# A change to a kernel

A Trainium2 kernel in Tile for eight cores. Each change is traced through the code before it is run; then its result is given, and at the end why.

## The inputs

From the reference program:

~~~python
D_MODEL = 1024
BATCH = 1
SEQ = 2048
DEPTH = 1
MIX_WIDTH = D_MODEL
HG_WIDTH = MIX_WIDTH // 2
HG_HEAD_DIM = 128
HG_HEADS = HG_WIDTH // HG_HEAD_DIM
HG_EXPAND = 128
HG_FDIM = HG_HEADS * HG_EXPAND
HG_CHUNK = 64
ATT_WIDTH = MIX_WIDTH - HG_WIDTH
ATT_HEAD_DIM = 64
ATT_HEADS = ATT_WIDTH // ATT_HEAD_DIM
DILATED_PAIRS = ((128, 1), (512, 4), (2048, 16))
ATT_BLOCK = 128
D_FF = ((8 * D_MODEL + 3 * 256 - 1) // (3 * 256)) * 256
RMS_EPS = 1e-6
IN_SIZES = (HG_FDIM, HG_FDIM, HG_WIDTH, HG_WIDTH, ATT_WIDTH, ATT_WIDTH, ATT_WIDTH)
IN_WIDTH = HG_FDIM * 2 + HG_WIDTH * 2 + ATT_WIDTH * 3
kernel_name = 'hybrid_hgrn2_dilated_attn_adaln_block'
_first_inputs = setup_float32
_narrow_inputs = setup_float32
_drawn_inputs = setup_float32
def setup_float32(seed: int = 0) -> dict:
    key = jax.random.key(0)
    ks = jax.random.split(key, 14)
    def nrm(k, shape, scale):
        return jax.random.normal(k, shape, jnp.float32) * scale
    return {
        'x': nrm(ks[0], (BATCH, SEQ, D_MODEL), 1.0),
        'c': nrm(ks[1], (BATCH, D_MODEL), 1.0),
        'w_ada': nrm(ks[2], (DEPTH, D_MODEL, 6 * D_MODEL), D_MODEL ** -0.5),
        'b_ada': nrm(ks[3], (DEPTH, 6 * D_MODEL), 0.01),
        'norm1_g': 1.0 + nrm(ks[4], (DEPTH, D_MODEL), 0.01),
        'w_in': nrm(ks[5], (DEPTH, D_MODEL, IN_WIDTH), D_MODEL ** -0.5),
        'hg_lb_logits': nrm(ks[6], (DEPTH + 1, HG_FDIM), 0.1),
        'hg_onorm_g': 1.0 + nrm(ks[7], (DEPTH, HG_HEAD_DIM), 0.01),
        'att_onorm_g': 1.0 + nrm(ks[8], (DEPTH, ATT_WIDTH), 0.01),
        'w_out': nrm(ks[9], (DEPTH, MIX_WIDTH, D_MODEL), MIX_WIDTH ** -0.5),
        'norm2_g': 1.0 + nrm(ks[10], (DEPTH, D_MODEL), 0.01),
        'w_gate_up': nrm(ks[11], (DEPTH, D_MODEL, 2 * D_FF), D_MODEL ** -0.5),
        'w_down': nrm(ks[12], (DEPTH, D_FF, D_MODEL), D_FF ** -0.5),
        'final_g': 1.0 + nrm(ks[13], (D_MODEL,), 0.01),
    }
def setup_float32(seed=0):
    import zlib
    import numpy as np
    out = dict(_first_inputs(seed))
    spreads = {}
    factors = {'b_ada': 3.473,
     'norm1_g': 8.0,
     'hg_lb_logits': 8.0,
     'hg_onorm_g': 8.0,
     'att_onorm_g': 8.0,
     'norm2_g': 8.0,
     'final_g': 5.576}
    for name, (base, spread) in spreads.items():
        noise = np.random.default_rng([zlib.crc32(name.encode()), seed]).standard_normal(out[name].shape)
        drawn = base * np.exp(spread * noise) if base else spread * noise
        out[name] = jnp.asarray(drawn.astype(out[name].dtype))
    for name, factor in factors.items():
        out[name] = (out[name] * factor).astype(out[name].dtype)
    return out
def setup_float32(seed=0):
    out = dict(_narrow_inputs(seed))
    wider = {'hg_onorm_g': 4.74, 'att_onorm_g': 12.0, 'norm2_g': 5.31, 'final_g': 6.38}
    for name, times in wider.items():
        mean = out[name].mean()
        out[name] = (mean + times * (out[name] - mean)).astype(out[name].dtype)
    return out
def setup_float32(seed=0):
    import zlib
    import numpy as np
    out = dict(_drawn_inputs(seed))
    spreads = {}
    factors = {}
    for name, (base, spread) in spreads.items():
        noise = np.random.default_rng([zlib.crc32(name.encode()), seed]).standard_normal(out[name].shape)
        drawn = base * np.exp(spread * noise) if base else spread * noise
        out[name] = jnp.asarray(drawn.astype(out[name].dtype))
    for name, factor in factors.items():
        out[name] = (out[name] * factor).astype(out[name].dtype)
    return out
def setup_inputs():
    return {k: jnp.asarray(v).astype(jnp.bfloat16) for k, v in setup_float32(0).items()}
~~~

## The kernel

This version passes the check below. Parts that the changes do not touch are left out, as marked.

~~~python
import numpy as np
import ml_dtypes
import concourse.bass as bass
from concourse import mybir
F32 = mybir.dt.float32
BF = mybir.dt.bfloat16
ACT = mybir.ActivationFunctionType
ALU = mybir.AluOpType
AX = mybir.AxisListType
GROUPS = [list(range(8))]
EPS = 1e-6
NEG = -1.0e30
def input_shard_spec():
    a = ("core_a", "core_b", "hbm")
    return {
        "x": (None, a, None),
        "c": (None, a),
        "w_ada": (None, a, None),
    }
def _np_consts():
    i = np.arange(128)
    prev = np.where(i[None, :] >= i[:, None], 0.0, NEG)
    self_ = np.where(i[None, :] <= i[:, None], 0.0, NEG)
    m256 = np.concatenate([prev, self_, prev, self_], 1)
    m128 = np.concatenate([self_] * 4, 1)
    selfT, nextT = self_.T, prev.T
    t256 = np.concatenate([selfT, nextT, selfT, nextT], 1)
    t128 = np.concatenate([selfT] * 4, 1)
    masks = np.concatenate([m256, m128, t256, t128], 1)
    s, t = i[:, None], i[None, :]
    base = ((s // 16 == t // 16) & (s <= t)).astype(np.float32)
    lv = []
    for L in (128, 64, 32):
        tt = np.array([n * L + L // 2 + j for n in range(128 // L) for j in range(L // 2)])[None, :]
        lv.append(((s // L == tt // L) & (s % L < L // 2)).astype(np.float32))
    hg = np.concatenate([base] + lv, 1)
    nmask = (i[:, None] // 32 == np.arange(4)[None, :]).astype(np.float32)
    sel32 = (i[:, None] % 32 == np.arange(32)[None, :]).astype(np.float32)
    out = np.concatenate([np.eye(128), masks, hg, nmask, sel32], 1)
    return out.astype(ml_dtypes.bfloat16)
def kernel(tc, ins, outs):
    nc = tc.nc
    out = outs[0]
    V, S, G, T = nc.vector, nc.scalar, nc.gpsimd, nc.tensor
    ctab = nc.inline_tensor(_np_consts(), name="ctab")
    from contextlib import ExitStack
    with ExitStack() as es:
        cst = es.enter_context(tc.sbuf_pool(name="cst", bufs=1))
# ... lines 49 to 51 left out
        def pa(shape=(128, 512), dt=F32):
            return psA.tile(list(shape), dt, tag="a", name="pa")
        def pb(shape=(128, 512), dt=F32):
            return psB.tile(list(shape), dt, tag="b", name="pb")
        cT = cst.tile([128, 1], BF, name="cT")
        nc.scalar.dma_start(out=cT[:], in_=ins["c"][0, :].rearrange("(p o) -> p o", o=1), allow_slow_non_contiguous=True)
        wadu = wa.tile([128, 2048], BF, tag="w", name="wadu")
        nc.sync.dma_start(out=wadu[:], in_=ins["w_ada"][0, :, 0:2048])
        ident_t = cst.tile([128, 128], BF, name="ident")
        ident = ident_t[:]
        nc.scalar.dma_start(out=ident, in_=ctab[:, 0:128])
        xr = cst.tile([128, 2, 1024], BF, name="xr")
        nc.sync.dma_start(out=xr[:], in_=ins["x"][0, :, :].rearrange("(j p) d -> p j d", p=128))
        stk = cst.tile([80, 128], BF, name="stk")
# ... lines 66 to 70 left out
        NST = r0 + 8
        SYNC = mybir.DependencyInfo(mybir.DependencyClass.Sync, mybir.DependencyReason.DATA)
        stream = []
        def wdma(out, in_, after=None):
            d = nc.sync.dma_start(out=out, in_=in_).ins
            if len(stream) >= 2:
                tc.add_manual_dep(d, stream[-2].name, SYNC)
            if after is not None:
                tc.add_manual_dep(d, after.name, SYNC)
            stream.append(d)
        def load_in(m, after=None):
            w = wa.tile([128, 8, 512], BF, tag="w", name="win")
            for a in range(2):
                wdma(w[:, a * 4:a * 4 + 4, :], ins["w_in"][0, a * 512:(a + 1) * 512, m * 512:(m + 1) * 512].rearrange("(k p) n -> p k n", p=128), after)
            return w
        def load_wout(i):
            w = wa.tile([128, 4, 1024], BF, tag="w", name="wo")
            for a in range(2):
                wdma(w[:, a * 2:a * 2 + 2, :], ins["w_out"][0, i * 512 + a * 256:i * 512 + (a + 1) * 256, :].rearrange("(k p) n -> p k n", p=128))
            return w
        def load_gu(i):
            w = wa.tile([128, 8, 512], BF, tag="w", name="gu")
            for a in range(2):
                wdma(w[:, :, a * 256:(a + 1) * 256], ins["w_gate_up"][0, :, a * 2816 + i * 256:a * 2816 + (i + 1) * 256].rearrange("(k p) n -> p k n", p=128))
            return w
        def load_dn(i):
            w = wa.tile([128, 4, 1024], BF, tag="w", name="dn")
            for a in range(2 if i < 5 else 1):
                wdma(w[:, a * 2:a * 2 + 2, :], ins["w_down"][0, i * 512 + a * 256:i * 512 + (a + 1) * 256, :].rearrange("(k p) n -> p k n", p=128))
            return w
        NCT = 2048 + 320 + 4 + 32
        ct = cst.tile([128, NCT], BF, name="ct")
        win = {}
        win[1] = load_in(1)
        m256, m128, t256, t128 = (ct[:, i * 512:(i + 1) * 512] for i in range(4))
        hgbase = ct[:, 2048:2176]
        hglv = [ct[:, 2176 + 64 * i:2240 + 64 * i] for i in range(3)]
        nmask = ct[:, 2368:2372]
        sel32 = ct[:, 2372:2404]
        cs = cst.tile([128, 1], F32, name="cs")
        S.activation(cs[:], cT[:], ACT.Sigmoid)
        ca = cst.tile([128, 1], BF, name="ca")
        V.tensor_tensor(ca[:], cs[:], cT[:], op=ALU.mult)
        eps = cst.tile([128, 1], F32, name="eps")
        V.memset(eps[:], EPS)
        mhalf = cst.tile([128, 2], F32, name="mhalf")
        V.memset(mhalf[:], -0.5)
        ones_t = cst.tile([128, 128], BF, name="ones")
        ones = ones_t[:]
        V.memset(ones, 1.0)
        ss = cst.tile([128, 2], F32, name="ss")
        junk = wa.tile([128, 2, 1024], F32, tag="w", name="junk")
        S.activation(junk[:, 0, :], xr[:, 0, :], ACT.Square, accum_out=ss[:, 0:1])
        S.activation(junk[:, 1, :], xr[:, 1, :], ACT.Square, accum_out=ss[:, 1:2])
        rr = cst.tile([128, 2], F32, name="rr")
# ... lines 126 to 130 left out
        mp1 = cst.tile([128, 16], F32, name="mp1")
        mp1i = V.tensor_copy(mp1[:], pm[:]).ins
        mg1 = cst.tile([128, 8, 16], F32, name="mg1")
        with tc.collective(replica_groups=GROUPS, shared_outs=[mg1[:]], sems=1) as cc:
            (rs,) = cc.sems
            n = cc.remote_dma_broadcast_einops(mg1[:], mp1[:], remote_sem=rs, repeat="R p f -> S p R f")
            cc.wait_inc(rs, n, acquire=[mg1[:]])
        for m in (2, 0):
            win[m] = load_in(m, mp1i)
# ... lines 140 to 144 left out
        cols = cst.tile([128, 80], F32, name="cols")
        V.tensor_copy(cols[:, 0:NST], pst[:, 0:NST])
        modv = cst.tile([128, 48], F32, name="modv")
        V.tensor_reduce(modv[:, 0:16], mg1[:].rearrange("p r f -> p f r"), axis=AX.X, op=ALU.add)
        V.tensor_tensor(modv[:, 0:16], modv[:, 0:16], cols[:, 0:16], op=ALU.add)
        A1 = cst.tile([128, 8], F32, name="A1")
        V.scalar_tensor_tensor(A1[:], modv[:, 8:16], 1.0, cols[:, 48:56], op0=ALU.add, op1=ALU.mult)
        xn = cst.tile([128, 2, 1024], BF, tag="xn", name="xn")
        for j in range(2):
            V.tensor_scalar(xn[:, j, :], xr[:, j, :], rr[:, j:j + 1], None, op0=ALU.mult)
        hT = cst.tile([128, 8, 258], BF, tag="hT", name="hT")[:, :, 0:256]
# ... lines 156 to 159 left out
        for kt in range(8):
# ... lines 161 to 165 left out
        mx = mx_es.enter_context(tc.sbuf_pool(name="mx", bufs=1, side="left"))
        def proj(m, pair):
            p = pa((128, 2, 256))
            for a in range(2):
                o = (pair * 2 + a) * 128
                for kt in range(8):
                    T.matmul(p[:, a, :], lhsT=win[m][:, kt, o:o + 128], rhs=hT[:, kt, :], start=(kt == 0), stop=(kt == 7))
            return p
        def f4(nm):
            return mx.tile([128, 1040], F32, tag="f4", bufs=5, name=nm)[:, 0:1024]
        def h2(nm):
            return mx.tile([128, 1024], BF, tag="h2", bufs=4, name=nm)
        l1 = cst.tile([128, 4], F32, name="l1")
        V.tensor_tensor(l1[:], cols[:, 69:73], cols[:, 73:77], op=ALU.subtract)
        lb = cst.tile([128, 4], F32, name="lb")
        S.activation(lb[:], l1[:], ACT.Sigmoid)
        olb = cst.tile([128, 4], F32, name="olb")
        V.tensor_scalar(olb[:], lb[:], -1.0, 1.0, op0=ALU.mult, op1=ALU.add)
        nolb = cst.tile([128, 4], F32, name="nolb")
        V.tensor_scalar(nolb[:], lb[:], -1.0, None, op0=ALU.add)
        ongh = cst.tile([128, 1], F32, name="ongh")
        V.tensor_scalar(ongh[:], cols[:, 68:69], 0.5, None, op0=ALU.mult)
        smask = mx.tile([128, 1024], BF, name="smask")
        V.memset(smask[:], 1.0)
        V.memset(smask[:].rearrange("p (c t) -> p c t", t=128)[:, :, 0:1], 0.0)
        qkv = mx.tile([128, 3, 8, 256], BF, name="qkv")
        V.memset(qkv[64:128, 0:2, :, :], 0.0)
        V.memset(qkv[64:65, 1, :, :], 1.0)
        zz = mx.tile([128, 512], BF, name="zz")
        V.memset(zz[:], 0.0)
        sgf = f4("sgf")
        for pair in range(2):
            p = proj(1, pair)
            S.activation(sgf[:, pair * 512:(pair + 1) * 512], p[:].rearrange("p a b -> p (a b)"), ACT.Sigmoid)
        bb = f4("bb")
        for h in range(4):
            S.activation(bb[:, h * 256:(h + 1) * 256], sgf[:, h * 256:(h + 1) * 256], ACT.Ln, scale=olb[:, h:h + 1], bias=lb[:, h:h + 1])
        kk = mx.tile([128, 1024], BF, name="kk")
# ... lines 204 to 207 left out
        Vh = mx.tile([128, 2, 512], BF, name="Vh")
        for j in range(2):
# ... lines 210 to 212 left out
            S.activation(Vh[:, j, :], p[:], ACT.Copy, scale=0.5)
        def vh(c):
            return Vh[:, c % 2, (c // 2) * 128:(c // 2 + 1) * 128]
        D = f4("D")
        D3 = D[:].rearrange("p (c t) -> p c t", t=128)
        G.tensor_tensor(D3, b3[:, :, 127:128].to_broadcast([128, 8, 128]), b3, op=ALU.subtract)
        E = h2("E")
# ... lines 220 to 222 left out
        kdT = mx.tile([128, 8, 128], BF, name="kdT")
# ... lines 224 to 227 left out
        ssend = mx.tile([128, 1040], F32, tag="f4", bufs=5, name="ssend")[:].rearrange("p (s f) -> p s f", s=8)
        for a in range(2):
            S.activation(ssend[:, :, 128:130].rearrange("p (h a) j -> p a h j", a=2)[:, a], b3[:, :, 127].rearrange("p (h j) -> p h j", j=2), ACT.Exp)
        for c2 in range(2):
# ... lines 232 to 243 left out
        srec = mx.tile([128, 1040], F32, tag="f4", bufs=5, name="srec")[:].rearrange("p (s f) -> p s f", s=8)
        with tc.collective(replica_groups=GROUPS, shared_outs=[srec], sems=1) as cc:
            (rs,) = cc.sems
            n = cc.remote_dma_broadcast_einops(srec, ssend, remote_sem=rs, rearrange="R P S F -> S P R F")
            cc.wait_inc(rs, n, acquire=[srec])
        qs = mx.tile([128, 1024], BF, name="qs")
        gs = mx.tile([128, 1024], BF, name="gs")
        def silu2(m, dst):
            for pair in range(2):
                p = proj(m, pair)
                pf = p[:].rearrange("p a b -> p (a b)")
                sg = mx.tile([128, 512], F32, tag="sg", bufs=2, name="sg")
                S.activation(sg[:], pf, ACT.Tanh, scale=0.5)
                V.scalar_tensor_tensor(dst[:, pair * 512:(pair + 1) * 512], sg[:], 1.0, pf, op0=ALU.add, op1=ALU.mult)
        silu2(0, qs)
        wadv = wa.tile([128, 4096], BF, tag="w", name="wadv")
        for a in range(2):
            wdma(wadv[:, a * 2048:(a + 1) * 2048], ins["w_ada"][0, :, 2048 + a * 2048:4096 + a * 2048])
        wout = [load_wout(i) for i in range(2)]
        gu = [load_gu(i) for i in range(11)]
        qsend = mx.tile([128, 8, 3, 256], BF, tag="q12", name="qsend")[0:64]
        for ci in range(3):
            for pair in range(2):
                p = proj(4 + ci, pair)
                sc_ = 0.125 if ci == 0 else 1.0
                S.activation(qsend[:, 4 * pair:4 * pair + 4:2, ci, :], p[0:64, :, :], ACT.Copy, scale=sc_)
                V.tensor_scalar(qsend[:, 4 * pair + 1:4 * pair + 4:2, ci, :], p[64:128, :, :], sc_, None, op0=ALU.mult)
        with tc.collective(replica_groups=GROUPS, shared_outs=[qkv[0:64]], sems=1) as cc:
            (rs,) = cc.sems
            n = cc.remote_dma_broadcast_einops(qkv[0:64], qsend, remote_sem=rs, rearrange="R P S J F -> S P J R F")
            cc.wait_inc(rs, n, acquire=[qkv[0:64]])
        St = f4("St").rearrange("p (c v) -> p c v", v=64)
        V.memset(St[:, 0, :], 0.0)
        V.tensor_copy(St[:, 1, :], srec[:, 0, 0:64])
        for c in range(1, 15):
            V.scalar_tensor_tensor(St[:, c + 1, :], St[:, c, :], srec[:, c // 2, 128 + c % 2:129 + c % 2], srec[:, c // 2, (c % 2) * 64:(c % 2) * 64 + 64], op0=ALU.mult, op1=ALU.add)
        rsend = mx.tile([128, 8, 2, 64], BF, name="rsend")
        V.tensor_copy(rsend[:], St[:].rearrange("p (s j) v -> p s j v", j=2))
        Sp = mx.tile([128, 2, 8, 64], BF, name="Sp")
        with tc.collective(replica_groups=GROUPS, shared_outs=[Sp[:]], sems=1) as cc:
            (rs,) = cc.sems
            n = cc.remote_dma_broadcast_einops(Sp[:], rsend[:], remote_sem=rs, rearrange="R P S J F -> S P J R F")
            cc.wait_inc(rs, n, acquire=[Sp[:]])
        silu2(3, gs)
        V.tensor_scalar(gs[:], gs[:], ongh[:], None, op0=ALU.mult)
        sc = []
        def level(li, L):
            nb = 1024 // L
            hL = L // 2
            bv = bb[:].rearrange("p (n t) -> p n t", t=L)
            D = f4("D")
            Dv = D[:].rearrange("p (n t) -> p n t", t=L)
            ref = bv[:, :, hL - 1:hL].to_broadcast([128, nb, hL])
            G.tensor_tensor(Dv[:, :, hL:], bv[:, :, hL:], ref, op=ALU.subtract)
            G.tensor_tensor(Dv[:, :, :hL], ref, bv[:, :, :hL], op=ALU.subtract)
            E = h2("E")
            S.activation(E[:], D[:], ACT.Exp)
            QK = h2("QK")
            Ev = E[:].rearrange("p (n t) -> p n t", t=L)
            Qv = QK[:].rearrange("p (n t) -> p n t", t=L)
            V.tensor_tensor(Qv[:, :, hL:], qs[:].rearrange("p (n t) -> p n t", t=L)[:, :, hL:], Ev[:, :, hL:], op=ALU.mult)
            V.tensor_tensor(Qv[:, :, :hL], kk[:].rearrange("p (n t) -> p n t", t=L)[:, :, :hL], Ev[:, :, :hL], op=ALU.mult)
            p = pb((128, 8, 64))
            for c in range(8):
                rv = QK[:, c * 128:(c + 1) * 128].rearrange("p (n t) -> p n t", t=L)[:, :, hL:]
                T.matmul(p[:, c, :], lhsT=QK[:, c * 128:(c + 1) * 128], rhs=rv, start=True, stop=True)
            sl = mx.tile([128, 8, 64], BF, name="sl%d" % L)
            V.tensor_tensor(sl[:], p[:], hglv[li].unsqueeze(1).to_broadcast([128, 8, 64]), op=ALU.mult)
            sc.append((L, sl))
        level(0, 128)
        level(1, 64)
        qf = qkv[:, 0, :, :].rearrange("p s t -> p (s t)")
        kf = qkv[:, 1, :, :].rearrange("p s t -> p (s t)")
        vf = qkv[0:64, 2, :, :].rearrange("p s t -> p (s t)")
        def tok(ap, br, idx, nblk, blk0):
            if br == 0:
                return ap[:, blk0 * 128:(blk0 + nblk) * 128]
            d = 4 if br == 1 else 16
            v = ap.rearrange("p (m d) -> p m d", d=d)
            return v[:, blk0 * 128:(blk0 + nblk) * 128, idx]
        mM = [mx.tile([128, 16], F32, name="mM%d" % i) for i in range(3)]
        two, one = [], []
# ... lines 326 to 333 left out
        for grp, w, mk in ((two, 256, m256), (one, 128, m128)):
# ... lines 335 to 352 left out
        nM = [mx.tile([128, 16], BF, name="nM%d" % i) for i in range(3)]
        for i in range(3):
            V.tensor_scalar(nM[i][:], mM[i][:], -1.0, None, op0=ALU.mult)
        l3 = mx.tile([128, 16, 4], BF, name="l3")
# ... lines 357 to 364 left out
        nm4 = mx.tile([4, 512], F32, name="nm4")
        V.tensor_copy(nm4[:], p0[:])
        V.tensor_tensor(nm4[:], nm4[:], p1[:], op=ALU.min)
        nm4b = mx.tile([4, 512], BF, name="nm4b")
        V.tensor_tensor(nm4b[:], nm4[:], p2[:], op=ALU.min)
        nc.scalar.dma_start(out=qf[64:65, :].rearrange("o (n t) -> o n t", n=4), in_=nm4b[:, :])
        vag = mx.tile([128, 3, 16, 128], BF, tag="q12", name="vag")
        G.memset(vag[:, :, :, 64:128], 1.0)
        for br in range(3):
            p = pa((128, 16, 64), BF)
            for b in range(16):
                if br == 0:
                    src = tok(vf, 0, 0, 1, b)
                elif br == 1:
                    src = tok(vf, 1, b // 4, 1, b % 4)
                else:
                    src = tok(vf, 2, b, 1, 0)
                T.transpose(p[:, b, :], src, ident[0:64, 0:64])
            S.activation(vag[:, br, :, 0:64], p[:], ACT.Copy)
        with tc.issue_after(lastred):
            for k in range(4):
                V.tensor_scalar(wout[1][:, k, :], wout[1][:, k, :], cols[:, 64 + k:65 + k], None, op0=ALU.mult)
        level(2, 32)
        bv = bb[:].rearrange("p (n t) -> p n t", t=16)
        D = f4("D")
        G.tensor_tensor(D[:].rearrange("p (n t) -> p n t", t=16), bv, bv[:, :, 7:8].to_broadcast([128, 64, 16]), op=ALU.subtract)
        E = h2("E")
        S.activation(E[:], D[:], ACT.Exp)
        qb = h2("qb")
        V.tensor_tensor(qb[:], qs[:], E[:], op=ALU.mult)
        E = h2("E")
        S.activation(E[:], D[:], ACT.Exp, scale=-1.0)
        kb = h2("kb")
        V.tensor_tensor(kb[:], kk[:], E[:], op=ALU.mult)
        sb = mx.tile([128, 8, 128], BF, name="sb")
        for c2 in range(2):
            p = pb((128, 4, 128))
            for j in range(4):
                c = c2 * 4 + j
                T.matmul(p[:, j, :], lhsT=kb[:, c * 128:(c + 1) * 128], rhs=qb[:, c * 128:(c + 1) * 128], start=True, stop=True)
            V.tensor_tensor(sb[:, c2 * 4:(c2 + 1) * 4, :], p[:], hgbase.unsqueeze(1).to_broadcast([128, 4, 128]), op=ALU.mult)
        E = h2("E")
        S.activation(E[:], bb[:], ACT.Exp)
        qe = mx.tile([128, 1024], BF, name="qe")
        V.tensor_tensor(qe[:], qs[:], E[:], op=ALU.mult)
        pm2 = pa((128, 32))
        for j in range(32):
            T.matmul(pm2[:, j:j + 1], lhsT=wadv[:, j * 128:(j + 1) * 128], rhs=ca[:], start=True, stop=True)
        mp2 = cst.tile([128, 32], F32, name="mp2")
        V.tensor_copy(mp2[:], pm2[:])
        mg2 = cst.tile([128, 8, 32], F32, name="mg2")
        with tc.collective(replica_groups=GROUPS, shared_outs=[mg2[:]], sems=1) as cc:
            (rs,) = cc.sems
            n = cc.remote_dma_broadcast_einops(mg2[:], mp2[:], remote_sem=rs, repeat="R p f -> S p R f")
            cc.wait_inc(rs, n, acquire=[mg2[:]])
        V.tensor_reduce(modv[:, 16:48], mg2[:].rearrange("p r f -> p f r"), axis=AX.X, op=ALU.add)
        V.tensor_tensor(modv[:, 16:48], modv[:, 16:48], cols[:, 16:48], op=ALU.add)
        A2 = cst.tile([128, 8], F32, name="A2")
        V.scalar_tensor_tensor(A2[:], modv[:, 32:40], 1.0, cols[:, 56:64], op0=ALU.add, op1=ALU.mult)
        xTr = mx.tile([128, 8, 256], BF, name="xTr")
# ... lines 425 to 430 left out
        for c2 in range(2):
# ... lines 432 to 441 left out
        mixT = mx.tile([128, 8, 256], BF, name="mixT")
# ... lines 443 to 445 left out
        for c2 in range(2):
# ... lines 447 to 452 left out
        acc = [pb() for _ in range(4)]
        for n_ in range(4):
            T.matmul(acc[n_][:], lhsT=zz[:, 0:128], rhs=zz[:], start=True, stop=True)
        two, one = [], []
        for b in range(16):
            (two if b < 15 else one).append((0, 0, b))
        for r in range(4):
            for n_ in range(4):
                (two if n_ < 3 else one).append((1, r, n_))
        for r in range(16):
            one.append((2, r, 0))
        for grp, w, mk in ((two, 256, t256), (one, 128, t128)):
            per = 512 // w
            for g0 in range(0, len(grp), per):
                items = grp[g0:g0 + per]
                nn = len(items)
                p = pa((128, per, w))
                T.matmul(p[:, 0:nn, :], lhsT=ident, rhs=mk[:, 0:nn * w], start=True, stop=False)
                for ii, (br, r, n_) in enumerate(items):
                    T.matmul(p[:, ii, :], lhsT=tok(kf, br, r, 1, n_), rhs=tok(qf, br, r, w // 128, n_), start=False, stop=(ii == nn - 1))
                P = mx.tile([128, per, w], BF, tag="P", bufs=4, name="P")
                S.activation(P[:, 0:nn, :], p[:, 0:nn, :], ACT.Exp)
                for ii, (br, r, n_) in enumerate(items):
                    vb = vag[:, br, n_ if br == 0 else (r * 4 + n_ if br == 1 else r), :]
                    if br == 0:
                        pieces = []
                        for q in range(w // 128):
                            blk = n_ + q
                            pieces.append((acc[blk // 4][:, (blk % 4) * 128:(blk % 4 + 1) * 128], P[:, ii, q * 128:(q + 1) * 128]))
                        if w == 256 and n_ % 4 != 3:
                            pieces = [(acc[n_ // 4][:, (n_ % 4) * 128:(n_ % 4) * 128 + 256], P[:, ii, :])]
                    elif br == 1:
                        pieces = [(acc[n_ + q][:].rearrange("p (m d) -> p m d", d=4)[:, :, r], P[:, ii, q * 128:(q + 1) * 128]) for q in range(w // 128)]
                    else:
                        pieces = [(acc[q][:].rearrange("p (m d) -> p m d", d=16)[:, :, r], P[:, ii, q * 32:(q + 1) * 32]) for q in range(4)]
                    for o_, pr in pieces:
                        T.matmul(o_, lhsT=vb, rhs=pr, start=False, stop=True, skip_group_check=True)
        asend = mx.tile([128, 8, 256], BF, tag="t4", name="asend")[0:64]
        rl2 = [f4("rl") for _ in range(2)]
        rls = [rl2[i // 2][0:64, (i % 2) * 512:(i % 2 + 1) * 512] for i in range(4)]
        for n_ in range(4):
            S.activation(rls[n_], acc[n_][64:128, :], ACT.Ln)
        for n_ in range(4):
            S.activation(rls[n_], rls[n_], ACT.Exp, scale=-1.0)
            V.tensor_tensor(asend[:, n_ * 2:n_ * 2 + 2, :].rearrange("p a b -> p (a b)"), acc[n_][0:64, :], rls[n_], op=ALU.mult)
        dmy = cst.tile([128, 1], F32, name="dmy")
        S.activation(dmy[0:64, :], rls[3][:, 511:512], ACT.Ln)
        arec = mx.tile([64, 8, 256], BF, name="arec")
        with tc.collective(replica_groups=GROUPS, shared_outs=[arec[:]], sems=1) as cc:
            (rs,) = cc.sems
            n = cc.remote_dma_broadcast_einops(arec[:], asend, remote_sem=rs, rearrange="R P S F -> S P R F")
            cc.wait_inc(rs, n, acquire=[arec[:]])
        bs2 = [f4("base").rearrange("p (o t) -> p o t", o=4) for _ in range(2)]
        for ot in range(8):
            p = pa((128, 256))
            for kt in range(4):
                T.matmul(p[:], lhsT=wout[0][:, kt, ot * 128:(ot + 1) * 128], rhs=mixT[:, kt, :], start=(kt == 0), stop=(kt == 3))
            V.scalar_tensor_tensor(bs2[ot // 4][:, ot % 4, :], p[:], modv[:, 16 + ot:17 + ot], xTr[:, ot, :], op0=ALU.mult, op1=ALU.add)
        ar = arec[:].rearrange("p (k two) t -> p k two t", two=2)
        araw = mx.tile([128, 4, 256], BF, name="araw")
        V.tensor_copy(araw[0:64], ar[:, :, 0, :])
        V.tensor_copy(araw[64:128], ar[:, :, 1, :])
        asq = mx.tile([128, 4, 256], BF, name="asq")
        p = pb((128, 256))
        for k in range(2):
            S.activation(asq[:, 2 * k:2 * k + 2, :], araw[:, 2 * k:2 * k + 2, :], ACT.Square)
        for k in range(4):
            T.matmul(p[:], lhsT=ones, rhs=asq[:, k, :], start=(k == 0), stop=(k == 3))
        ars = mx.tile([128, 256], F32, name="ars")
        S.activation(ars[:], p[:], ACT.Ln, scale=1.0 / 512, bias=eps[:])
        S.activation(ars[:], ars[:], ACT.Exp, scale=-0.5)
        S.activation(dmy[:], ars[:, 255:256], ACT.Ln)
        for k in range(2):
            V.tensor_tensor(mixT[:, 4 + 2 * k:6 + 2 * k, :], araw[:, 2 * k:2 * k + 2, :], ars[:].unsqueeze(1).to_broadcast([128, 2, 256]), op=ALU.mult)
        x2T = cst.tile([128, 8, 256], BF, tag="xn", name="x2T")
        hx = cst.tile([128, 8, 258], BF, tag="hT", name="hx")
        V.tensor_copy(hx[:, :, 256], modv[:, 24:32])
        x2q = mx.tile([128, 8, 256], BF, tag="t4", name="x2q")
        pss = pb((128, 256))
        for ot in range(8):
            p = pa((128, 256))
            for kt in range(4):
                T.matmul(p[:], lhsT=wout[1][:, kt, ot * 128:(ot + 1) * 128], rhs=mixT[:, 4 + kt, :], start=(kt == 0), stop=(kt == 3))
            V.scalar_tensor_tensor(x2T[:, ot, :], p[:], modv[:, 16 + ot:17 + ot], bs2[ot // 4][:, ot % 4, :], op0=ALU.mult, op1=ALU.add)
            V.tensor_scalar(hx[:, ot, 0:256], x2T[:, ot, :], A2[:, ot:ot + 1], None, op0=ALU.mult)
            S.activation(x2q[:, ot, :], x2T[:, ot, :], ACT.Square)
        for ot in range(8):
            T.matmul(pss[:], lhsT=ones, rhs=x2q[:, ot, :], start=(ot == 0), stop=(ot == 7))
        r2 = cst.tile([128, 256], F32, name="r2")
        S.activation(r2[:], pss[:], ACT.Ln, scale=1.0 / 1024, bias=eps[:])
        S.activation(r2[:], r2[:], ACT.Exp, scale=-0.5)
        S.activation(dmy[:], r2[:, 255:256], ACT.Silu)
        mx_es.close()
        es2 = es.enter_context(ExitStack())
        fp = es2.enter_context(tc.sbuf_pool(name="fp", bufs=1, side="left"))
        dn = [load_dn(i) for i in range(6)]
        fgb = fp.tile([128, 1024], BF, name="fgb")
        nc.scalar.dma_start(out=fgb[:], in_=ins["final_g"][:].partition_broadcast(128))
        aT = fp.tile([128, 22, 256], BF, name="aT")
        for j in range(22):
            pg, pu = pa((128, 257)), pb((128, 257))
            w = gu[j // 2]
            o = (j % 2) * 128
            for a, p in ((0, pg), (1, pu)):
                for kt in range(8):
                    T.matmul(p[:], lhsT=w[:, kt, a * 256 + o:a * 256 + o + 128], rhs=hx[:, kt, 0:257], start=(kt == 0), stop=(kt == 7))
            bc = fp.tile([128, 2], F32, tag="bc", bufs=3, name="bc")
            S.activation(bc[:, 0:1], pg[:, 256:257], ACT.Copy)
            S.activation(bc[:, 1:2], pu[:, 256:257], ACT.Copy)
            tg = fp.tile([128, 256], F32, tag="tg", bufs=3, name="tg")
            V.tensor_tensor(tg[:], pg[:, 0:256], r2[:], op=ALU.mult)
            sl_ = fp.tile([128, 256], F32, tag="sl", bufs=3, name="sl_")
            S.activation(sl_[:], tg[:], ACT.Silu, bias=bc[:, 0:1])
            tu = fp.tile([128, 256], F32, tag="tu", bufs=3, name="tu")
            V.tensor_tensor(tu[:], pu[:, 0:256], r2[:], op=ALU.mult)
            li = V.scalar_tensor_tensor(aT[:, j, :], tu[:], bc[:, 1:2], sl_[:], op0=ALU.add, op1=ALU.mult).ins
            if j == 6:
                later = li
        with tc.issue_after(later):
            x2t = fp.tile([128, 2, 1024], BF, name="x2t")
            pts = []
            for j in range(2):
                p = pb((128, 8, 128), BF)
                for kt in range(8):
                    T.transpose(p[:, kt, :], x2T[:, kt, j * 128:(j + 1) * 128], ident)
                V.tensor_copy(x2t[:, j, :].rearrange("p (k t) -> p k t", k=8), p[:])
            g2b = fp.tile([128, 1024], F32, name="g2b")
            for kt in range(8):
                dg = fp.tile([128, 128], BF, tag="dg", bufs=2, name="dg")
                V.tensor_scalar(dg[:], ident, modv[:, 40 + kt:41 + kt], None, op0=ALU.mult)
                p = pb((128, 128))
                T.matmul(p[:], lhsT=ones, rhs=dg[:], start=True, stop=True)
                V.tensor_copy(g2b[:, kt * 128:(kt + 1) * 128], p[:])
        for t in range(2):
            y = fp.tile([128, 1024], F32, tag="y", bufs=2, name="y")
            s2 = fp.tile([128, 2], F32, tag="s2", bufs=2, name="s2")
            jk = fp.tile([128, 512], F32, tag="jk", bufs=2, name="jk")
            for n_ in range(2):
                ps = pb()
                for j in range(22):
                    T.matmul(ps[:], lhsT=aT[:, j, t * 128:(t + 1) * 128], rhs=dn[j // 4][:, j % 4, n_ * 512:(n_ + 1) * 512], start=(j == 0), stop=(j == 21))
# ... lines 594 to 598 left out
            s3 = fp.tile([128, 1], F32, tag="s3", bufs=2, name="s3")
# ... lines 600 to 602 left out
            yo = fp.tile([128, 2, 512], BF, tag="yo", bufs=2, name="yo")
            V.tensor_scalar(yo[:, 0, :], y[:, 0:512], s3[:], None, op0=ALU.mult)
            S.activation(yo[:, 1, :], y[:, 512:1024], ACT.Copy, scale=s3[:])
            evs = [fp.tile([128, 8, 512], BF, name="ev%d%d" % (t, n_)) for n_ in range(2)]
            with tc.collective(replica_groups=GROUPS, shared_outs=[e[:] for e in evs], sems=2) as cc:
                ns_ = [cc.remote_dma_broadcast_einops(evs[n_][:], yo[:, n_, :], remote_sem=cc.sems[n_], repeat="R p f -> S p R f") for n_ in range(2)]
                for n_ in range(2):
                    cc.wait_inc(cc.sems[n_], ns_[n_], acquire=[evs[n_][:]])
            for n_ in range(2):
                nc.sync.dma_start(out=out[0, :, n_ * 512:(n_ + 1) * 512].rearrange("(s j p) d -> j p s d", s=8, p=128)[t], in_=evs[n_][:])
~~~

## The check

Each version is built for the chip and then run in the instruction-level simulator with its race detector on. The run must end, and the outputs must be finite and agree with the reference within bounds. A version can fail by a data race, a semaphore race, a deadlock, NaN or inf, wrong values, a read of memory that it has not written, or a refusal by the build. The simulator fills memory that was never written with NaN and refuses most reads of bytes that still belong to an earlier tile. Tile gives a tile its slot at its first write; tiles of one tag take their slots in the order in which the code first writes them, while other ready work may be reordered; a deadlock over slots is found when the kernel is built.

## Change 1, to the kernel above

~~~diff
--- before.py
+++ after.py
@@ -23,10 +23,7 @@
     self_ = np.where(i[None, :] <= i[:, None], 0.0, NEG)
     m256 = np.concatenate([prev, self_, prev, self_], 1)
     m128 = np.concatenate([self_] * 4, 1)
-    selfT, nextT = self_.T, prev.T
-    t256 = np.concatenate([selfT, nextT, selfT, nextT], 1)
-    t128 = np.concatenate([selfT] * 4, 1)
-    masks = np.concatenate([m256, m128, t256, t128], 1)
+    masks = np.concatenate([m256, m128], 1)
     s, t = i[:, None], i[None, :]
     base = ((s // 16 == t // 16) & (s <= t)).astype(np.float32)
     lv = []
@@ -98,15 +95,15 @@
             for a in range(2 if i < 5 else 1):
                 wdma(w[:, a * 2:a * 2 + 2, :], ins["w_down"][0, i * 512 + a * 256:i * 512 + (a + 1) * 256, :].rearrange("(k p) n -> p k n", p=128))
             return w
-        NCT = 2048 + 320 + 4 + 32
+        NCT = 1024 + 320 + 4 + 32
         ct = cst.tile([128, NCT], BF, name="ct")
         win = {}
         win[1] = load_in(1)
-        m256, m128, t256, t128 = (ct[:, i * 512:(i + 1) * 512] for i in range(4))
-        hgbase = ct[:, 2048:2176]
-        hglv = [ct[:, 2176 + 64 * i:2240 + 64 * i] for i in range(3)]
-        nmask = ct[:, 2368:2372]
-        sel32 = ct[:, 2372:2404]
+        m256, m128 = (ct[:, i * 512:(i + 1) * 512] for i in range(2))
+        hgbase = ct[:, 1024:1152]
+        hglv = [ct[:, 1152 + 64 * i:1216 + 64 * i] for i in range(3)]
+        nmask = ct[:, 1344:1348]
+        sel32 = ct[:, 1348:1380]
         cs = cst.tile([128, 1], F32, name="cs")
         S.activation(cs[:], cT[:], ACT.Sigmoid)
         ca = cst.tile([128, 1], BF, name="ca")
@@ -261,31 +258,6 @@
             wdma(wadv[:, a * 2048:(a + 1) * 2048], ins["w_ada"][0, :, 2048 + a * 2048:4096 + a * 2048])
         wout = [load_wout(i) for i in range(2)]
         gu = [load_gu(i) for i in range(11)]
-        qsend = mx.tile([128, 8, 3, 256], BF, tag="q12", name="qsend")[0:64]
-        for ci in range(3):
-            for pair in range(2):
-                p = proj(4 + ci, pair)
-                sc_ = 0.125 if ci == 0 else 1.0
-                S.activation(qsend[:, 4 * pair:4 * pair + 4:2, ci, :], p[0:64, :, :], ACT.Copy, scale=sc_)
-                V.tensor_scalar(qsend[:, 4 * pair + 1:4 * pair + 4:2, ci, :], p[64:128, :, :], sc_, None, op0=ALU.mult)
-        with tc.collective(replica_groups=GROUPS, shared_outs=[qkv[0:64]], sems=1) as cc:
-            (rs,) = cc.sems
-            n = cc.remote_dma_broadcast_einops(qkv[0:64], qsend, remote_sem=rs, rearrange="R P S J F -> S P J R F")
-            cc.wait_inc(rs, n, acquire=[qkv[0:64]])
-        St = f4("St").rearrange("p (c v) -> p c v", v=64)
-        V.memset(St[:, 0, :], 0.0)
-        V.tensor_copy(St[:, 1, :], srec[:, 0, 0:64])
-        for c in range(1, 15):
-            V.scalar_tensor_tensor(St[:, c + 1, :], St[:, c, :], srec[:, c // 2, 128 + c % 2:129 + c % 2], srec[:, c // 2, (c % 2) * 64:(c % 2) * 64 + 64], op0=ALU.mult, op1=ALU.add)
-        rsend = mx.tile([128, 8, 2, 64], BF, name="rsend")
-        V.tensor_copy(rsend[:], St[:].rearrange("p (s j) v -> p s j v", j=2))
-        Sp = mx.tile([128, 2, 8, 64], BF, name="Sp")
-        with tc.collective(replica_groups=GROUPS, shared_outs=[Sp[:]], sems=1) as cc:
-            (rs,) = cc.sems
-            n = cc.remote_dma_broadcast_einops(Sp[:], rsend[:], remote_sem=rs, rearrange="R P S J F -> S P J R F")
-            cc.wait_inc(rs, n, acquire=[Sp[:]])
-        silu2(3, gs)
-        V.tensor_scalar(gs[:], gs[:], ongh[:], None, op0=ALU.mult)
         sc = []
         def level(li, L):
             nb = 1024 // L
@@ -312,6 +284,57 @@
             sc.append((L, sl))
         level(0, 128)
         level(1, 64)
+        level(2, 32)
+        bv = bb[:].rearrange("p (n t) -> p n t", t=16)
+        D = f4("D")
+        G.tensor_tensor(D[:].rearrange("p (n t) -> p n t", t=16), bv, bv[:, :, 7:8].to_broadcast([128, 64, 16]), op=ALU.subtract)
+        E = h2("E")
+        S.activation(E[:], D[:], ACT.Exp)
+        qb = h2("qb")
+        V.tensor_tensor(qb[:], qs[:], E[:], op=ALU.mult)
+        E = h2("E")
+        S.activation(E[:], D[:], ACT.Exp, scale=-1.0)
+        kb = h2("kb")
+        V.tensor_tensor(kb[:], kk[:], E[:], op=ALU.mult)
+        sb = mx.tile([128, 8, 128], BF, name="sb")
+        for c2 in range(2):
+            p = pb((128, 4, 128))
+            for j in range(4):
+                c = c2 * 4 + j
+                T.matmul(p[:, j, :], lhsT=kb[:, c * 128:(c + 1) * 128], rhs=qb[:, c * 128:(c + 1) * 128], start=True, stop=True)
+            V.tensor_tensor(sb[:, c2 * 4:(c2 + 1) * 4, :], p[:], hgbase.unsqueeze(1).to_broadcast([128, 4, 128]), op=ALU.mult)
+        E = h2("E")
+        S.activation(E[:], bb[:], ACT.Exp)
+        qe = mx.tile([128, 1024], BF, name="qe")
+        V.tensor_tensor(qe[:], qs[:], E[:], op=ALU.mult)
+        qsend = mx.tile([128, 8, 3, 256], BF, tag="q12", name="qsend")[0:64]
+        with tc.collective(replica_groups=GROUPS, shared_outs=[qkv[0:64, 0:2], qkv[0:64, 2]], sems=2) as cc:
+            for ci in range(3):
+                for pair in range(2):
+                    p = proj(4 + ci, pair)
+                    sc_ = 0.125 if ci == 0 else 1.0
+                    S.activation(qsend[:, 4 * pair:4 * pair + 4:2, ci, :], p[0:64, :, :], ACT.Copy, scale=sc_)
+                    V.tensor_scalar(qsend[:, 4 * pair + 1:4 * pair + 4:2, ci, :], p[64:128, :, :], sc_, None, op0=ALU.mult)
+                if ci == 1:
+                    n0 = cc.remote_dma_broadcast_einops(qkv[0:64, 0:2], qsend[:, :, 0:2], remote_sem=cc.sems[0], rearrange="R P S J F -> S P J R F")
+                if ci == 2:
+                    n1 = cc.remote_dma_broadcast_einops(qkv[0:64, 2], qsend[:, :, 2], remote_sem=cc.sems[1], rearrange="R P S F -> S P R F")
+            cc.wait_inc(cc.sems[0], n0, acquire=[qkv[0:64, 0:2]])
+            cc.wait_inc(cc.sems[1], n1, acquire=[qkv[0:64, 2]])
+        St = f4("St").rearrange("p (c v) -> p c v", v=64)
+        V.memset(St[:, 0, :], 0.0)
+        V.tensor_copy(St[:, 1, :], srec[:, 0, 0:64])
+        for c in range(1, 15):
+            V.scalar_tensor_tensor(St[:, c + 1, :], St[:, c, :], srec[:, c // 2, 128 + c % 2:129 + c % 2], srec[:, c // 2, (c % 2) * 64:(c % 2) * 64 + 64], op0=ALU.mult, op1=ALU.add)
+        rsend = mx.tile([128, 8, 2, 64], BF, name="rsend")
+        V.tensor_copy(rsend[:], St[:].rearrange("p (s j) v -> p s j v", j=2))
+        Sp = mx.tile([128, 2, 8, 64], BF, name="Sp")
+        with tc.collective(replica_groups=GROUPS, shared_outs=[Sp[:]], sems=1) as cc:
+            (rs,) = cc.sems
+            n = cc.remote_dma_broadcast_einops(Sp[:], rsend[:], remote_sem=rs, rearrange="R P S J F -> S P J R F")
+            cc.wait_inc(rs, n, acquire=[Sp[:]])
+        silu2(3, gs)
+        V.tensor_scalar(gs[:], gs[:], ongh[:], None, op0=ALU.mult)
         qf = qkv[:, 0, :, :].rearrange("p s t -> p (s t)")
         kf = qkv[:, 1, :, :].rearrange("p s t -> p (s t)")
         vf = qkv[0:64, 2, :, :].rearrange("p s t -> p (s t)")
@@ -384,29 +407,6 @@
         with tc.issue_after(lastred):
             for k in range(4):
                 V.tensor_scalar(wout[1][:, k, :], wout[1][:, k, :], cols[:, 64 + k:65 + k], None, op0=ALU.mult)
-        level(2, 32)
-        bv = bb[:].rearrange("p (n t) -> p n t", t=16)
-        D = f4("D")
-        G.tensor_tensor(D[:].rearrange("p (n t) -> p n t", t=16), bv, bv[:, :, 7:8].to_broadcast([128, 64, 16]), op=ALU.subtract)
-        E = h2("E")
-        S.activation(E[:], D[:], ACT.Exp)
-        qb = h2("qb")
-        V.tensor_tensor(qb[:], qs[:], E[:], op=ALU.mult)
-        E = h2("E")
-        S.activation(E[:], D[:], ACT.Exp, scale=-1.0)
-        kb = h2("kb")
-        V.tensor_tensor(kb[:], kk[:], E[:], op=ALU.mult)
-        sb = mx.tile([128, 8, 128], BF, name="sb")
-        for c2 in range(2):
-            p = pb((128, 4, 128))
-            for j in range(4):
-                c = c2 * 4 + j
-                T.matmul(p[:, j, :], lhsT=kb[:, c * 128:(c + 1) * 128], rhs=qb[:, c * 128:(c + 1) * 128], start=True, stop=True)
-            V.tensor_tensor(sb[:, c2 * 4:(c2 + 1) * 4, :], p[:], hgbase.unsqueeze(1).to_broadcast([128, 4, 128]), op=ALU.mult)
-        E = h2("E")
-        S.activation(E[:], bb[:], ACT.Exp)
-        qe = mx.tile([128, 1024], BF, name="qe")
-        V.tensor_tensor(qe[:], qs[:], E[:], op=ALU.mult)
         pm2 = pa((128, 32))
         for j in range(32):
             T.matmul(pm2[:, j:j + 1], lhsT=wadv[:, j * 128:(j + 1) * 128], rhs=ca[:], start=True, stop=True)
@@ -461,17 +461,20 @@
                 (two if n_ < 3 else one).append((1, r, n_))
         for r in range(16):
             one.append((2, r, 0))
-        for grp, w, mk in ((two, 256, t256), (one, 128, t128)):
+        for grp, w in ((two, 256), (one, 128)):
             per = 512 // w
             for g0 in range(0, len(grp), per):
                 items = grp[g0:g0 + per]
                 nn = len(items)
                 p = pa((128, per, w))
-                T.matmul(p[:, 0:nn, :], lhsT=ident, rhs=mk[:, 0:nn * w], start=True, stop=False)
                 for ii, (br, r, n_) in enumerate(items):
-                    T.matmul(p[:, ii, :], lhsT=tok(kf, br, r, 1, n_), rhs=tok(qf, br, r, w // 128, n_), start=False, stop=(ii == nn - 1))
+                    T.matmul(p[:, ii, :], lhsT=tok(kf, br, r, 1, n_), rhs=tok(qf, br, r, w // 128, n_), start=True, stop=True)
                 P = mx.tile([128, per, w], BF, tag="P", bufs=4, name="P")
                 S.activation(P[:, 0:nn, :], p[:, 0:nn, :], ACT.Exp)
+                for q in range(w // 128):
+                    sgn = -1 if q else 1
+                    Pq = P[:, 0:nn, q * 128:(q + 1) * 128]
+                    G.affine_select(out=Pq, in_=Pq, compare_op=ALU.is_ge, fill=0.0, base=0, pattern=[[0, nn], [sgn, 128]], channel_multiplier=-sgn)
                 for ii, (br, r, n_) in enumerate(items):
                     vb = vag[:, br, n_ if br == 0 else (r * 4 + n_ if br == 1 else r), :]
                     if br == 0:
@@ -487,20 +490,26 @@
                         pieces = [(acc[q][:].rearrange("p (m d) -> p m d", d=16)[:, :, r], P[:, ii, q * 32:(q + 1) * 32]) for q in range(4)]
                     for o_, pr in pieces:
                         T.matmul(o_, lhsT=vb, rhs=pr, start=False, stop=True, skip_group_check=True)
-        asend = mx.tile([128, 8, 256], BF, tag="t4", name="asend")[0:64]
-        rl2 = [f4("rl") for _ in range(2)]
-        rls = [rl2[i // 2][0:64, (i % 2) * 512:(i % 2 + 1) * 512] for i in range(4)]
+        identf = mx.tile([128, 128], F32, name="identf")
+        V.tensor_copy(identf[:], ident)
+        ob = mx.tile([128, 2048], F32, name="ob")
+        lr = cst.tile([128, 16], F32, name="lr")
+        asend = mx.tile([128, 8, 2, 64], BF, name="asend")
         for n_ in range(4):
-            S.activation(rls[n_], acc[n_][64:128, :], ACT.Ln)
-        for n_ in range(4):
-            S.activation(rls[n_], rls[n_], ACT.Exp, scale=-1.0)
-            V.tensor_tensor(asend[:, n_ * 2:n_ * 2 + 2, :].rearrange("p a b -> p (a b)"), acc[n_][0:64, :], rls[n_], op=ALU.mult)
-        dmy = cst.tile([128, 1], F32, name="dmy")
-        S.activation(dmy[0:64, :], rls[3][:, 511:512], ACT.Ln)
-        arec = mx.tile([64, 8, 256], BF, name="arec")
+            ns = slice(n_ * 512, (n_ + 1) * 512)
+            if n_ % 2:
+                S.activation(ob[0:65, ns], acc[n_][0:65, :], ACT.Copy)
+            else:
+                V.tensor_copy(ob[0:65, ns], acc[n_][0:65, :])
+            p = pa((128, 4, 65))
+            for b in range(4):
+                T.transpose(p[:, b, :], ob[0:65, n_ * 512 + b * 128:n_ * 512 + (b + 1) * 128], identf[0:65, 0:65])
+            V.reciprocal(lr[:, n_ * 4:n_ * 4 + 4], p[:, :, 64])
+            V.tensor_tensor(asend[:, 2 * n_:2 * n_ + 2].rearrange("p s j e -> p (s j) e"), p[:, :, 0:64], lr[:, n_ * 4:n_ * 4 + 4].unsqueeze(2).to_broadcast([128, 4, 64]), op=ALU.mult)
+        arec = mx.tile([128, 8, 2, 64], BF, name="arec")
         with tc.collective(replica_groups=GROUPS, shared_outs=[arec[:]], sems=1) as cc:
             (rs,) = cc.sems
-            n = cc.remote_dma_broadcast_einops(arec[:], asend, remote_sem=rs, rearrange="R P S F -> S P R F")
+            n = cc.remote_dma_broadcast_einops(arec[:].rearrange("p s j e -> p s (j e)"), asend[:].rearrange("p s j e -> p s (j e)"), remote_sem=rs, rearrange="R P S F -> S P R F")
             cc.wait_inc(rs, n, acquire=[arec[:]])
         bs2 = [f4("base").rearrange("p (o t) -> p o t", o=4) for _ in range(2)]
         for ot in range(8):
@@ -508,22 +517,21 @@
             for kt in range(4):
                 T.matmul(p[:], lhsT=wout[0][:, kt, ot * 128:(ot + 1) * 128], rhs=mixT[:, kt, :], start=(kt == 0), stop=(kt == 3))
             V.scalar_tensor_tensor(bs2[ot // 4][:, ot % 4, :], p[:], modv[:, 16 + ot:17 + ot], xTr[:, ot, :], op0=ALU.mult, op1=ALU.add)
-        ar = arec[:].rearrange("p (k two) t -> p k two t", two=2)
-        araw = mx.tile([128, 4, 256], BF, name="araw")
-        V.tensor_copy(araw[0:64], ar[:, :, 0, :])
-        V.tensor_copy(araw[64:128], ar[:, :, 1, :])
-        asq = mx.tile([128, 4, 256], BF, name="asq")
-        p = pb((128, 256))
-        for k in range(2):
-            S.activation(asq[:, 2 * k:2 * k + 2, :], araw[:, 2 * k:2 * k + 2, :], ACT.Square)
-        for k in range(4):
-            T.matmul(p[:], lhsT=ones, rhs=asq[:, k, :], start=(k == 0), stop=(k == 3))
-        ars = mx.tile([128, 256], F32, name="ars")
-        S.activation(ars[:], p[:], ACT.Ln, scale=1.0 / 512, bias=eps[:])
-        S.activation(ars[:], ars[:], ACT.Exp, scale=-0.5)
-        S.activation(dmy[:], ars[:, 255:256], ACT.Ln)
-        for k in range(2):
-            V.tensor_tensor(mixT[:, 4 + 2 * k:6 + 2 * k, :], araw[:, 2 * k:2 * k + 2, :], ars[:].unsqueeze(1).to_broadcast([128, 2, 256]), op=ALU.mult)
+        sa = cst.tile([128, 2], F32, name="sa")
+        ra = cst.tile([128, 2], F32, name="ra")
+        asq = mx.tile([128, 2, 512], BF, name="asq")
+        an = mx.tile([128, 2, 512], BF, name="an")
+        pt = pb((128, 4, 256), BF)
+        for j in range(2):
+            S.activation(asq[:, j, :].rearrange("p (s e) -> p s e", s=8), arec[:, :, j, :], ACT.Square, accum_out=sa[:, j:j + 1])
+        V.tensor_scalar(ra[:], sa[:], 1.0 / 512, EPS, op0=ALU.mult, op1=ALU.add)
+        G.tensor_tensor(ra[:], ra[:], mhalf[:], op=ALU.pow)
+        for j in range(2):
+            V.tensor_scalar(an[:, j, :].rearrange("p (s e) -> p s e", s=8), arec[:, :, j, :], ra[:, j:j + 1], None, op0=ALU.mult)
+            for k in range(4):
+                T.transpose(pt[:, k, j * 128:(j + 1) * 128], an[:, j, k * 128:(k + 1) * 128], ident)
+        V.tensor_copy(mixT[:, 4:6, :], pt[:, 0:2, :])
+        S.activation(mixT[:, 6:8, :], pt[:, 2:4, :], ACT.Copy)
         x2T = cst.tile([128, 8, 256], BF, tag="xn", name="x2T")
         hx = cst.tile([128, 8, 258], BF, tag="hT", name="hx")
         V.tensor_copy(hx[:, :, 256], modv[:, 24:32])
@@ -538,6 +546,7 @@
             S.activation(x2q[:, ot, :], x2T[:, ot, :], ACT.Square)
         for ot in range(8):
             T.matmul(pss[:], lhsT=ones, rhs=x2q[:, ot, :], start=(ot == 0), stop=(ot == 7))
+        dmy = cst.tile([128, 1], F32, name="dmy")
         r2 = cst.tile([128, 256], F32, name="r2")
         S.activation(r2[:], pss[:], ACT.Ln, scale=1.0 / 1024, bias=eps[:])
         S.activation(r2[:], r2[:], ACT.Exp, scale=-0.5)
@@ -549,7 +558,24 @@
         fgb = fp.tile([128, 1024], BF, name="fgb")
         nc.scalar.dma_start(out=fgb[:], in_=ins["final_g"][:].partition_broadcast(128))
         aT = fp.tile([128, 22, 256], BF, name="aT")
+        def token_rows():
+            x2t = fp.tile([128, 2, 1024], BF, name="x2t")
+            for j in range(2):
+                p = pb((128, 8, 128), BF)
+                for kt in range(8):
+                    T.transpose(p[:, kt, :], x2T[:, kt, j * 128:(j + 1) * 128], ident)
+                V.tensor_copy(x2t[:, j, :].rearrange("p (k t) -> p k t", k=8), p[:])
+            g2b = fp.tile([128, 1024], F32, name="g2b")
+            for kt in range(8):
+                dg = fp.tile([128, 128], BF, tag="dg", bufs=2, name="dg")
+                V.tensor_scalar(dg[:], ident, modv[:, 40 + kt:41 + kt], None, op0=ALU.mult)
+                p = pb((128, 128))
+                T.matmul(p[:], lhsT=ones, rhs=dg[:], start=True, stop=True)
+                V.tensor_copy(g2b[:, kt * 128:(kt + 1) * 128], p[:])
+            return x2t, g2b
         for j in range(22):
+            if j == 6:
+                x2t, g2b = token_rows()
             pg, pu = pa((128, 257)), pb((128, 257))
             w = gu[j // 2]
             o = (j % 2) * 128
@@ -565,24 +591,7 @@
             S.activation(sl_[:], tg[:], ACT.Silu, bias=bc[:, 0:1])
             tu = fp.tile([128, 256], F32, tag="tu", bufs=3, name="tu")
             V.tensor_tensor(tu[:], pu[:, 0:256], r2[:], op=ALU.mult)
-            li = V.scalar_tensor_tensor(aT[:, j, :], tu[:], bc[:, 1:2], sl_[:], op0=ALU.add, op1=ALU.mult).ins
-            if j == 6:
-                later = li
-        with tc.issue_after(later):
-            x2t = fp.tile([128, 2, 1024], BF, name="x2t")
-            pts = []
-            for j in range(2):
-                p = pb((128, 8, 128), BF)
-                for kt in range(8):
-                    T.transpose(p[:, kt, :], x2T[:, kt, j * 128:(j + 1) * 128], ident)
-                V.tensor_copy(x2t[:, j, :].rearrange("p (k t) -> p k t", k=8), p[:])
-            g2b = fp.tile([128, 1024], F32, name="g2b")
-            for kt in range(8):
-                dg = fp.tile([128, 128], BF, tag="dg", bufs=2, name="dg")
-                V.tensor_scalar(dg[:], ident, modv[:, 40 + kt:41 + kt], None, op0=ALU.mult)
-                p = pb((128, 128))
-                T.matmul(p[:], lhsT=ones, rhs=dg[:], start=True, stop=True)
-                V.tensor_copy(g2b[:, kt * 128:(kt + 1) * 128], p[:])
+            V.scalar_tensor_tensor(aT[:, j, :], tu[:], bc[:, 1:2], sl_[:], op0=ALU.add, op1=ALU.mult)
         for t in range(2):
             y = fp.tile([128, 1024], F32, tag="y", bufs=2, name="y")
             s2 = fp.tile([128, 2], F32, tag="s2", bufs=2, name="s2")
~~~

### Trace

1. The diff in order.
 - `_np_consts`: masks shrink from 2048 to 1024 columns. `NCT` becomes 1380 and the offsets of `hgbase`, `hglv`, `nmask`, `sel32` fall by 1024.
 - The qkv send, the `St` scan, the `Sp` send and `silu2(3, gs)` move behind `level(0..2)`, `sb` and `qe`, which move up (tags `f4`, `h2`, `q12`; PSUM tags `a`, `b`).
 - The qkv collective gets two semaphores and two sends, with the projections inside it.
 - Score loop: the mask matmul goes, each item has `start=True, stop=True`, and `G.affine_select` edits `P` after `Exp`.
 - Attention output: new `identf`, `ob`, `lr`, token-major `asend` and `arec`.
 - Attention norm: `sa`, `ra`, `an`, `pt` replace `araw`, `ars` and the ones-matmul.
 - `dmy` moves down, and `token_rows()` replaces the `issue_after(later)` block.

2. Constants. `hg` is 128 + 3·64 = 320 columns, so after the identity the table holds 1024 + 320 + 4 + 32 = 1380 = `NCT`. `hglv` runs 1152 to 1344, `nmask` 1344 to 1348, `sel32` 1348 to 1380, all consistent. The line that loads `ct` is left out. No printed line of the new version names `t256` or `t128`.

3. Slots after the move. From `srec` on, the printed `f4` writes are D(128), D(64), D(32), D(16), `St`, `base`, `base`. Does a D wait for something that comes later? The long-lived holders are `bb` (until `E = exp(bb)`) and `srec` (until the `St` scan), with `ssend` until its send. `sgf` and the earlier D can go once their readers, partly left out, are done, and each level's D ends at its own `Exp`. Two slots suffice for the turnover. For `h2`, at most E, `qb`, E, `kb` are held and each E ends at its multiply. No cycle appears.

4. The moved values. `qs` comes from `silu2(0, qs)`, and `kk` and `bb` from earlier code, so all are written before `level(2, 32)`. `gs` and `Sp` are still written ahead of the `mixT` loops. `wa` tiles for `gu` are requested ahead of `proj(4..6)` both before and after, and those projections read only `win` and `hT`, so they do not depend on `gu`.

5. Two-part qkv send. Source `qsend[:, :, 0:2]` is [64, 8, 2, 256] and destination `qkv[0:64, 0:2]` is [64, 2, 8, 256], matching `R P S J F -> S P J R F`. The second pair is [64, 8, 256] each. At `ci == 1` planes 0 and 1 of `qsend` are filled for both pairs, and plane 2 only at `ci == 2`, so each send follows its writes. Each part has its own semaphore and its own `wait_inc`; the memsets touch partitions 64 to 127 only.

6. Score matmuls. Each item now is one complete group in its own columns of one bank. A later `start=True` clears bits and not data, as the Trainium skill's PSUM page states, and no item accumulates again. `P[:, 0:nn]` reads only written columns.

7. The `affine_select` geometry. Partition is key s, free index is query t. For q = 0 the test is t − s ≥ 0, which equals `selfT`. For q = 1, `sgn = -1` gives s − t ≥ 0, which equals `nextT`. `P` is SBUF, legal for GpSimd, and the AV matmuls read it afterwards. The selected set is right.

8. What does `Exp` now see at disallowed positions? Earlier the identity matmul put −1e30 there, so `Exp` returned 0. Now the raw score minus the row shift reaches `Exp`. The shift comes through `qf[64:65]` (`nm4b`, the min over three branches of −max) against the ones row `qkv[64:65, 1]`. The code of the max pass is left out, but it iterates with `m256` and `m128`, so the maximum covers allowed keys. It bounds allowed positions only.

9. Size of those scores. `norm1_g` is about 8 after the factor 8.0, and `A1` multiplies it by 1 + scale, where scale has a spread near 0.5. The normalised rows thus have a root mean square near 9. `w_in` has scale 1/32 over 1024 inputs, so q and k elements are near 9. The score sums 64 products of about 80 and is scaled by 0.125: 8 · 80 / 8, a spread of about 80. No norm or clip of q or k appears between `proj` and `qsend`.

10. First trip. For branch 0, n_ = 0, query 0 may attend only key 0, in all three branches, so its shift is its own score. Keys 1 to 127 are future keys, present in `p[:, 0, 0:128]`. Their difference from that score has a spread near 115. fp32 `exp` overflows above about 88.7, so roughly a fifth of 127 entries exceed it. A middle block has many allowed keys, so its excess is rarer; the 16 items of branch 2 again contain their segment's first queries against later keys, so more overflow there. `S.activation(P[:, 0:nn, :], ..., ACT.Exp)` thus writes +inf into `P`; bf16 has the same exponent range and does not save it.

11. Does the select close it? It follows the write and fills 0 by selection, so a pure select would leave acc finite. It does not prevent inf from being produced by `Exp`, which is an infinity on the way, and the check names inf as a failure. Whether the simulator inspects this intermediate is not shown; the values themselves are near certain.

12. Output part. `acc` rows 64 to 127 hold sums because `vag` columns 64 to 127 are ones; `ob[0:65]` takes rows 0 to 64. Transposes are F32 in, F32 PSUM out, [128, 4, 65] = 1040 bytes, one bank. `lr` reads column 64, and the multiply has one PSUM input. Block s·2 + j lands in `asend[:, s, j]`, so `arec[:, R, j]` is head R, token j·128 + p.

13. Norm part. `accum_out` gives row sums; `ra = (sa/512 + EPS)^-0.5` uses `mhalf` [128, 2]. Feature R·64 + e in `an` transposes to `mixT[4 + k]`, the same order as the old `araw` halves. `pt` is 2048 bytes, one bank; by then the `acc` tiles have been copied out. The `mx` growth is some KiB (mainly `ob`, 8 KiB) against removals; the total cannot be formed.

14. Tail. `dmy` is written by the `Silu` line, its first use. `token_rows` at j = 6 reads `x2T` and `modv`, both complete, and returns the names used later.

15. Weighing. Layouts, slots and semaphores close on the printed lines. The one finding is the unmasked `Exp`, which with these inputs should overflow to inf already in the first group of items. The forecast is inf on the way; the doubt is whether a select that discards it lets the version through.

Verdict before the run: it produces NaN or inf (chance of passing: 27 in 100).

### Result

The version produced NaN or inf.

~~~text
concourse.bass_interp.WorkerFailure: Worker process crashed during simulation: 1 (exit code 1), 2 (exit code 1), 3 (exit code 1), 4 (exit code 1), 5 (exit code 1), 6 (exit code 1), 7 (exit code 1), 8 (exit code 1)
Worker 1 raised bass_rust.NonfiniteError: dt.float32@pa_1059_set:[[512, 128], [1, 512]]_acted has 92 nonfinite elements, 0.140380859375%
(The other workers' errors are in this exception's `raised`, and on stderr.)
~~~

## Trying a fix

Steps 8 to 11 of the trace found it. Worker 1's `pa_1059` set, `[[512, 128], [1, 512]]`, is one full score group of 128 · 512 = 65536 values; 92 of them are the printed 0.140380859375%, and `_acted` points to the `Exp` result, ahead of `affine_select`. A repair must bound `Exp`'s input at disallowed positions.

~~~diff
--- before.py
+++ after.py
@@ -470,4 +470,5 @@
                 for ii, (br, r, n_) in enumerate(items):
                     T.matmul(p[:, ii, :], lhsT=tok(kf, br, r, 1, n_), rhs=tok(qf, br, r, w // 128, n_), start=True, stop=True)
+                V.tensor_scalar(p[:, 0:nn, :], p[:, 0:nn, :], 60.0, None, op0=ALU.min)
                 P = mx.tile([128, per, w], BF, tag="P", bufs=4, name="P")
                 S.activation(P[:, 0:nn, :], p[:, 0:nn, :], ACT.Exp)
~~~

The cap keeps every `Exp` result at or below about 1.1e26, finite in float32 and bf16. Allowed scores have the maximum subtracted and exceed 0 only by bf16 rounding of the shift, so 60 does not touch them; the select zeroes the rest. No tile is added, and the in-place PSUM access is one input of 4 bytes per element. What remains is the code behind the `Exp`, among it the select, the float32 transposes and the new norm, whose layouts closed. Chance of passing: 80 in 100.

The patched version passed the check.

The run confirms that a finite input bound lets the whole version pass; the patched version was not run on a chip. It removes what the check reports: no infinity is formed, and `affine_select` still zeroes the forbidden pairs. Without the cap the select writes the same zeros over those entries, so by the printed code what the attention matmuls read is unchanged, and the patch only quiets the check. It gives up nothing of the change's layout but adds one VectorE instruction per group. That allowed scores lie below 60 rests on the left-out max pass; the pass is consistent with it.

## Why change 1 failed

The rule comes from the message: the simulator checks the activation's own result, so a select that later discards an infinity is too late.

Before the change, the matmul of `ident` with `mk` put −1e30 on forbidden pairs ahead of `Exp`, which returned 0 there whatever the score. A shift that covers allowed keys alone was then enough.

On a chip the infinities would be replaced by `fill=0.0` before the attention matmuls read `P`, so by the printed code only the checker objects (not run).

The trace in hindsight. The forecast was right. Steps 8 to 10 decided it, and step 11 saw that the later select does not stop the infinity from forming. Step 1 is false where it says "`level(0..2)`, `sb` and `qe`, which move up": `level(0, 128)` and `level(1, 64)` are unchanged context, and only `level(2, 32)`, `sb` and `qe` move. Step 8 rests on the left-out max pass, and the "first group" in step 15 is not confirmed, since the message does not name the group. The result settles the doubt of step 11: the intermediate is inspected. It also shows that the build found room, which step 13 left open. The patched version's pass agrees with the finding of step 15 that layouts, slots and semaphores close.

To carry over. When a mask moves from before an `Exp` to a select after it, check whether the subtracted maximum covers the masked entries too; if it covers allowed keys only, estimate the excess against about 88.7, since the simulator checks the result of the `Exp` itself.
